# A change to a kernel

A Trainium2 kernel in raw Bass. Each change is traced through the code before it is run; then its result is given, and at the end why.

## The inputs

From the reference program:

~~~python
D_MODEL = 1024
BATCH = 1
SEQ = 512
DEPTH = 1
D_MIX = D_MODEL
D_S5 = D_MIX // 2
S5_GROUP = 16
N_S5_GROUPS = D_S5 // S5_GROUP
S5_STATE = 64
D_GDN = D_MIX - D_S5
GDN_HEAD_DIM = 128
N_GDN_HEADS = D_GDN // GDN_HEAD_DIM
CONV_WIDTH = 4
CHUNK = 64
D_IN = D_S5 + 4 * D_GDN + 2 * N_GDN_HEADS
N_EXPERT_GROUPS = 4
EXPERTS_PER_GROUP = 8
N_EXPERTS = N_EXPERT_GROUPS * EXPERTS_PER_GROUP
TOP_K_IN_GROUP = 2
D_EXPERT = D_MODEL // 4
N_MOD = 6
EPS = 1e-6
DEPTH_2 = 2
N_META = 16
BLOCK = 128
PAD = BLOCK - N_META
D_RNN = D_MODEL
LRU_BLOCKS = 8
LRU_BS = D_RNN // LRU_BLOCKS
LRU_C = 8.0
CONV_A = 4
N_Q_HEADS = 16
N_KV_HEADS = 2
HEAD_DIM = 64
Q_PER_KV = N_Q_HEADS // N_KV_HEADS
WINDOW = 128
Q_DIM = N_Q_HEADS * HEAD_DIM
KV_DIM = N_KV_HEADS * HEAD_DIM
EVEN_IN = 2 * D_RNN + Q_DIM + 2 * KV_DIM
EVEN_MIX = D_RNN + Q_DIM
D_SSM = 2 * D_MODEL
SSD_HEADDIM = 64
SSD_HEADS = D_SSM // SSD_HEADDIM
SSD_GROUPS = 8
SSD_HPG = SSD_HEADS // SSD_GROUPS
SSD_STATE = 128
CONV_C = 4
def setup_inputs(seed=0):
    out = dict(first_inputs(seed))
    for name, value in second_inputs(seed + 1).items():
        if name != "x":
            out[name + "_2"] = value
    return out
def setup_inputs(seed=0):
    import zlib
    import numpy as np
    out = dict(_drawn_inputs(seed))
    spreads = {}
    factors = {'norm1_g': 3.403,
     'lam_re': 64.0,
     'log_step': 101.464,
     's5_b_re': 158.568,
     's5_b_im': 150.832,
     's5_c_re': 167.456,
     's5_c_im': 157.536,
     'w_glu': 2.837,
     'b_glu': 64.0,
     'gdn_norm_g': 3.889,
     'l0_lru_b_a_2': 33.578,
     'l0_lru_b_x_2': 8.0,
     'l0_ffn_conv_b_2': 5.375,
     'l1_ssm_conv_b_2': 7.726,
     'l1_ffn_conv_b_2': 8.0,
     'norm2_g': 6.214,
     'lam_im': 35.304}
    for name, (base, spread) in spreads.items():
        noise = np.random.default_rng([zlib.crc32(name.encode()), seed]).standard_normal(out[name].shape)
        drawn = base * np.exp(spread * noise) if base else spread * noise
        out[name] = jnp.asarray(drawn.astype(out[name].dtype))
    for name, factor in factors.items():
        out[name] = (out[name] * factor).astype(out[name].dtype)
    return out
~~~

## The kernel

This version passes the check below. Parts that the changes do not touch are left out, as marked.

~~~python
from contextlib import ExitStack
import numpy as np
import concourse.bass as bass
from concourse import mybir
F32 = mybir.dt.float32
I32 = mybir.dt.int32
U32 = mybir.dt.uint32
ALU = mybir.AluOpType
ACT = mybir.ActivationFunctionType
AX = mybir.AxisListType.X
P = 128
WORK = 30720
# ... lines 13 to 15 left out
META = 16
T2 = SEQ + META
HALF = T2 // 2
# ... lines 19 to 22 left out
CHUNKS = SEQ // P
LEVELS = 7
EXPERTS = 32
GROUPS = 4
# ... lines 27 to 29 left out
MSTEPS = [0, 0, 0, 0] + 6 * [1, 0, 0] + [1, 1]
MSLOTS = 6
MPAIR, MWHICH, MSLOT, MBEFORE, MLOADS = [], [], [], [], []
# ... lines 33 to 50 left out
HEAD = 64
Q_TILES = Q_HEADS * HEAD // P
FF = 2816 // P
SSD_X = 16
SSD_G = 8
SSD_H = 32
CH2 = [(0, META)] + [(META + P * i, P) for i in range(4)]
WSLOTS = 4
UNIT = 16 * P
# ... lines 60 to 87 left out
PARAMS = [("c", 8), ("b_ada", 48), ("norm1_g", 8), ("norm2_g", 8), ("normf_g", 8), ("s5_d", 4), ("b_glu", 4),
# ... lines 89 to 92 left out
          ("pre2", 8), ("post2", 8), ("ssm_w", 128), ("ssm_b", 32), ("gate_norm", 16), ("d_skip", 16),
          ("dt_bias2", 32), ("a_log2", 32), ("fpre2", 8), ("fpost2", 8), ("fw2", 132), ("fb2", 44)]
PCOL, _n = {}, 0
for _name, _w in PARAMS:
    PCOL[_name] = _n
# ... lines 98 to 104 stand in the diff
    CCOL[_name] = _n
    _n += _w
NCON = _n
FAR = 1e30
def shape_constants():
    out = np.zeros((P, NCON), np.float32)
    def put(name, a):
        out[:, CCOL[name]:CCOL[name] + a.shape[-1]] = a
# ... lines 113 to 123 left out
    put("dist0", np.concatenate([far(i >= m, i - m)], 1))
    own = far(i >= j, i - j)
    put("dist1", np.concatenate([np.minimum(META + i - m, P).astype(np.float32), own], 1))
    dist = i + P - band
    put("dist2", np.concatenate([np.full((P, META), float(P), np.float32), far((dist >= 0) & (dist < P), dist)], 1))
# ... lines 129 to 134 stand in the diff
    put("out_at", (2 * token + np.arange(2 * CHUNKS)[None, :] // CHUNKS - NOWHERE).astype(np.float32))
    put("eps", np.full((P, 1), EPS, np.float32))
    return out
def program(nc, a):
    with ExitStack() as ctx:
# ... lines 140 to 142 left out
        def sem(name):
            if name not in sems:
                sems[name] = ctx.enter_context(nc.semaphore(name))
            return sems[name]
# ... lines 147 to 151 left out
        sq = sb("sq", 2, T2)
        rs = sb("rs", T2)
# ... lines 154 to 157 left out
        ps = ctx.enter_context(nc.psum_tensor("ps", [P, 8, 512], F32))
        def at(off, *shape):
            n = int(np.prod(shape))
            v = work[:, off:off + n]
            if len(shape) == 1:
                return v
            names = " ".join(f"d{i}" for i in range(len(shape)))
            return v.rearrange(f"p ({names}) -> p {names}", **{f"d{i}": s for i, s in enumerate(shape)})
        def pcol(name, i=0, n=1):
            return par[:, PCOL[name] + i:PCOL[name] + i + n]
        def ccol(name, i=0, n=1):
            return con[:, CCOL[name] + i:CCOL[name] + i + n]
        ident, ones, upto, eps = ccol("ident", 0, P), ccol("ones", 0, P), ccol("upto", 0, P), ccol("eps")
        def pair(q, half=0, n=512):
# ... lines 172 to 174 left out
        def halves(x):
            return x.rearrange("p (s n) -> p s n", s=2)
# ... lines 177 to 219 left out
        mw = [at(3 * UNIT * n, 3 * UNIT) for n in (1, 2, 3, 0)]
# ... lines 221 to 235 left out
        r32 = [at(R0 + 144 + 128 * n, CHUNKS, EXPERTS) for n in range(6)]
# ... lines 237 to 266 left out
        z2 = at(0, SSD_X, T2)
        xbc = at(8448, SSD_X + 2 * SSD_G, T2)
        st2 = at(25344, SSD_H, HEAD)
# ... lines 270 to 276 stand in the diff
        eg2 = [at_u(1024 + 512 * n, 512).rearrange("p (h n) -> p h n", h=4) for n in range(2)]
# ... lines 278 to 285 stand in the diff
            def load_unit(n, slot, waits=True):
                if waits:
                    name, count = ENDED[n - WSLOTS]
                    sp.wait_ge(sem(name), count)
                sp.dma_start(ring[:, slot, :], a["stream"][n]).then_inc(sem(f"unit_loaded{slot}"), 16)
# ... lines 291 to 294 left out
            def stream_rest(stage):
                n0, units = U0[stage] + WSLOTS, dict((s[0], s[1]) for s in STAGES)[stage] - WSLOTS
                trips = max(units, 0) // WSLOTS
                if trips > 1 and stage != "in1":
                    per = ENDED[n0][1] - ENDED[n0 - WSLOTS][1]
                    with sp.Fori(0, trips) as i:
                        for j in range(WSLOTS):
                            slot = (n0 + j) % WSLOTS
                            sp.wait_ge(sem("tile_done"), i * per + ENDED[n0 + j - WSLOTS][1])
                            sp.dma_start(ring[:, slot, :], a["stream"][i * WSLOTS + (n0 + j)]
                                         ).then_inc(sem(f"unit_loaded{slot}"), 16)
# ... lines 306 to 309 left out
            sp.dma_start(par[:, :], a["params"]).then_inc(sem("inputs_loaded"), 16)
            sp.dma_start(con[:, :], a["consts"]).then_inc(sem("inputs_loaded"), 16)
            sp.dma_start(h[:, :, META:T2], a["x_fm"]).then_inc(sem("inputs_loaded"), 16)
            stream_first("mod1")
            sp.dma_start(s5w, a["s5"]).then_inc(sem("weights_loaded"), 16)
            sp.dma_start(wgate, a["w_gates"].rearrange("p (k n) -> p k n", k=DT)).then_inc(sem("weights_loaded"), 16)
            sp.dma_start(wrouter[:, :, :], a["w_router"].rearrange("p (k n) -> p k n", k=DT)).then_inc(sem("weights_loaded"), 16)
            sp.dma_start(h[:, :, 0:META], a["meta_fm"]).then_inc(sem("weights_loaded"), 16)
            stream_rest("mod1")
            for stage in ("in1", "glu"):
                stream_first(stage)
# ... lines 321 to 335 stand in the diff
            sp.wait_ge(sem("tile_done"), Q0["out1"] + DT)
            load_expert(3)
            load_expert(4)
# ... lines 339 to 347 stand in the diff
            for p in range(2):
                sp.wait_ge(sem(f"rows_stored{p}"), 16 * (len(MSTEPS) // 2))
            for c in range(CHUNKS):
                sp.dma_start(yk[:, c, :, :], rows_out[2 * P * c:2 * P * (c + 1), :].rearrange("(p t) n -> p t n", t=2)
                             ).then_inc(sem(f"result_loaded{c // 2}"), 16)
            load_unit(U0["in0"], U0["in0"] % WSLOTS)
            sp.wait_ge(sem("moe_added"), DT)
            sp.dma_start(w_lru, a["w_lru"].rearrange("p (m k n) -> p m k n", m=2, k=LRU)).then_inc(sem("lru_loaded"), 16)
            sp.dma_start(wdt[:, :, :], a["w_dt"].rearrange("p (k n) -> p k n", k=DT)).then_inc(sem("lru_loaded"), 16)
# ... lines 357 to 360 left out
            for half, (lo, hi) in enumerate(((META, HALF), (HALF, T2))):
                for k in range(DT):
                    sp.wait_ge(sem("h_updated"), (6 + half) * DT + k + 1)
                    sp.dma_start(a["out"][:, k, lo - META:hi - META], h[:, k, lo:hi]).then_inc(sem("out_stored"), 16)
            sp.wait_ge(sem("out_stored"), 32 * DT)
# ... lines 366 to 368 left out
        def _(pe):
# ... lines 370 to 395 left out
            pe.wait_ge(sem("cz_ready"), 1)
# ... lines 397 to 429 left out
            def s5_in(j):
# ... lines 431 to 434 left out
                lo = 32 * (j % 4)
# ... lines 436 to 439 left out
            def s5_out(j):
# ... lines 441 to 443 left out
                lo = 32 * (j % 4)
# ... lines 445 to 464 left out
            unit_wait(U0["glu"])
            pe.wait_ge(sem("y5_gelu"), NS5)
# ... lines 467 to 473 stand in the diff
            pe.wait_ge(sem("silu_qkv"), 12)
            pe.wait_ge(sem("csum_read"), 1)
            for c in range(CHUNKS):
# ... lines 477 to 479 left out
                bank = 4 + 2 * (c % 2)
# ... lines 481 to 487 left out
                for hd in range(HEADS):
                    m = pe.matmul(ps[:, 2, hd * P:(hd + 1) * P], gate[:, 4 * c + hd:4 * c + hd + 1].broadcast_to([P, P]),
                                  upto, start=True, stop=True)
# ... lines 491 to 579 left out
            m.then_inc(sem("router_done"), 1)
            for c in range(CHUNKS):
                for s in range(2):
                    if c >= 1:
                        pe.wait_ge(sem("xtok_read"), 2 * c + s - 1)
# ... lines 585 to 591 stand in the diff
                              start=(j == 0), stop=(j == c))
# ... lines 593 to 599 stand in the diff
            m.then_inc(sem("places_done"), 1)
            def rows_turned(s):
                p = s % 2
# ... lines 603 to 608 left out
            def gate_up(s):
                p = s % 2
                pe.wait_ge(sem("xt_read"), s + 1)
                for n in (2 * s, 2 * s + 1):
                    if MSTEPS[s]:
                        pe.wait_ge(sem(f"over_loaded{n % 2}"), 16 * (MSTEPS[:s].count(1) + 1))
                    else:
                        pe.wait_ge(sem(f"gu_loaded{MSLOT[n]}"), 16 * MLOADS[n])
# ... lines 617 to 689 left out
                if t == 2 * LRU:
                    lru_gates(LRU - 1)
            pe.wait_ge(sem("tile_read"), q0 + 27 + 2)
# ... lines 693 to 699 stand in the diff
                lo, cnt = CH2[c]
                if n >= 2:
                    pe.wait_ge(sem("scores_read"), n - 1)
                for e in range(2):
                    rows = slice(64 * e, 64 * e + 64)
# ... lines 705 to 715 left out
            def turn(n):
# ... lines 717 to 719 left out
                if n == 0:
                    pe.wait_ge(sem("v_read"), 1)
# ... lines 722 to 876 left out
            pe.wait_ge(sem("ssm_silu"), 2 * SSD_X)
            SSD = [(c, g) for c in range(len(CH2)) for g in range(SSD_G)]
            def ssd_in(n):
                c, g = SSD[n]
# ... lines 881 to 891 stand in the diff
                for e in range(2):
                    m = pe.transpose(ps[0:cnt, b + 1, (2 + e) * P:(3 + e) * P], xbc[:, 2 * g + e, tok], ident)
                m.then_inc(sem("ssd_in_done"), 1)
            def ssd_out(n):
                c, g = SSD[n]
                lo, cnt = CH2[c]
                pe.wait_ge(sem("ssd_dve"), n + 1)
                pe.wait_ge(sem("ssd_pool"), n + 1)
                if n >= 2:
# ... lines 901 to 932 stand in the diff
        def _(act):
            def norm_squares(n, src, ready, count0, ncols):
                for k in range(DT):
# ... lines 936 to 939 left out
                    act.activation(sq[:, k % 2, 0:ncols], src(k), ACT.Square).then_inc(sem("squares_ready"), 1)
# ... lines 941 to 952 left out
            act.activation(cz[:, :, 31], pcol("c", 0, DT), ACT.Silu).then_inc(sem("cz_ready"), 1)
            norm_squares(0, lambda k: h[:, k, META:T2], lambda k: ("inputs_loaded", INPUTS), 0, SEQ)
            norm_root(0, SEQ)
            act.activation(s5s[:, 0, :], pcol("log_step", 0, 16), ACT.Exp).then_inc(sem("s5_trig"), 1)
            act.wait_ge(sem("s5_angle"), 1)
# ... lines 958 to 961 left out
            act.activation(modrow, ps[:, 3, 0:P], ACT.Copy).then_inc(sem("mod_copied"), 1)
# ... lines 963 to 970 left out
            for t in range(NS5):
                act.wait_ge(sem("tile_done"), q0 + t + 1)
                act.activation(us5[:, t, :], pair(q0 + t), ACT.Copy).then_inc(sem("tile_read"), 1)
            for j in range(16):
                q = q0 + NS5 + j
                act.wait_ge(sem("tile_done"), q + 1)
                if j < 12:
# ... lines 978 to 981 left out
                    act.activation(cbuf[j % 2][:, 3:], pair(q), ACT.Copy).then_inc(sem("tile_read"), 1)
                else:
                    act.activation(z1[:, j - 12, :], pair(q), ACT.Silu).then_inc(sem("tile_read"), 1)
# ... lines 985 to 987 left out
                if j >= 8:
                    act.wait_ge(sem("silu_qkv"), j - 7)
                    act.wait_ge(sem("squares_used"), j - 1)
                    act.activation(sq[:, j % 2, 0:SEQ], qkv[:, j - 8, :], ACT.Square).then_inc(sem("squares_ready"), 1)
# ... lines 992 to 995 left out
            act.activation(modrow, ps[:, 3, 0:P], ACT.Copy).then_inc(sem("mod_copied"), 1)
# ... lines 997 to 1000 left out
            act.activation(sp2, sp2, ACT.Exp).then_inc(sem("softplus_exp"), 1)
            act.wait_ge(sem("softplus_one"), 1)
            act.activation(sp3, sp3, ACT.Ln)
# ... lines 1004 to 1010 stand in the diff
                    act.wait_ge(sem("mix1_ready"), t)
                act.activation(sig, pair(Q0["glu"] + t), ACT.Sigmoid, bias=pcol("b_glu", t)
                               ).then_inc(sem("tile_read"), 1)
            act.wait_ge(sem("tail_arg"), 1)
            act.activation(ecs, csum, ACT.Exp)
            act.activation(egt, gtot, ACT.Exp)
            act.activation(etail, etail, ACT.Exp).then_inc(sem("gate_exps"), 1)
            for c in range(CHUNKS):
                act.wait_ge(sem("diff_ready"), c + 1)
                act.activation(dtmp, dtmp, ACT.Exp).then_inc(sem("decay_ready"), 1)
# ... lines 1021 to 1091 left out
            def tile_copy(q, out, func=ACT.Copy, scale=1.0):
                act.wait_ge(sem("tile_done"), q + 1)
                act.activation(halves(out), pair2(q), func, scale=scale).then_inc(sem("tile_read"), 1)
            def lru_functions(i):
# ... lines 1096 to 1107 left out
                act.activation(t_lru[:, b, :], t_lru[:, b, :], ACT.Sqrt).then_inc(sem("lru_root"), 1)
# ... lines 1109 to 1119 left out
            for t in range(Q_TILES):
                tile_copy(q0 + 2 * LRU + t, q_fm[:, t, :], scale=HEAD ** -0.5)
                if t == 0:
                    lru_functions(LRU - 1)
# ... lines 1124 to 1130 stand in the diff
            ATT = [(c, hp) for c in range(len(CH2)) for hp in range(Q_TILES)]
            for n in range(len(ATT) + 2):
                if n < len(ATT):
                    c, hp = ATT[n]
                    cnt, nk, b = CH2[c][1], (META, META + P, META + 2 * P, META + 2 * P, META + 2 * P)[c], n % 3
# ... lines 1136 to 1152 left out
                if n >= 2:
                    c, hp = ATT[n - 2]
                    lo, cnt = CH2[c]
# ... lines 1156 to 1229 left out
            for t in range(4):
                act.wait_ge(sem("tile_done"), q0 + t + 1)
                src = pair2(q0 + t) if t != 2 else ps[:, 4:6, 0:HALF]
                act.activation(halves(z2[:, t, :]), src, ACT.Silu).then_inc(sem("tile_read"), 1)
# ... lines 1234 to 1240 left out
            def ssm_tile(t, par):
# ... lines 1242 to 1244 left out
                act.activation(halves(pad[par][:, 3:]), pair2(q0 + par), ACT.Copy).then_inc(sem("tile_read"), 1)
# ... lines 1246 to 1259 left out
            act.activation(sb2, sb2, ACT.Exp).then_inc(sem("softplus_exp"), 1)
            act.wait_ge(sem("softplus_one"), 3)
            act.activation(sc2, sc2, ACT.Ln)
            act.activation(egt2[:, 0, :], pcol("a_log2", 0, SSD_H), ACT.Exp).then_inc(sem("softplus_ln"), 1)
            act.wait_ge(sem("tail_arg"), 2)
# ... lines 1265 to 1291 stand in the diff
        ROUND = 12582912.0
        PI_A = 6.28125
        PI_B = float(np.float32(np.floor((2 * np.pi - PI_A) * 2 ** 21) / 2 ** 21))
        PI_C = float(np.float32(2 * np.pi - PI_A - PI_B))
        @block.vector
        def _(dve):
            def ts(out, x, s1, s2, op0, op1=None):
                return dve.tensor_scalar(out, x, s1, s2, op0, op1) if op1 is not None else dve.tensor_scalar(out, x, s1, None, op0)
            def tt(out, x, y, op):
                return dve.tensor_tensor(out, x, y, op)
            def stt(out, x, s, y, op0, op1):
                return dve.scalar_tensor_tensor(out=out, in0=x, scalar=s, in1=y, op0=op0, op1=op1)
            mul, add, sub, lo_, hi_ = ALU.mult, ALU.add, ALU.subtract, ALU.min, ALU.max
            def norm_apply(n, gain, src, dst, ncols, shift=None):
# ... lines 1306 to 1309 left out
                if shift is None:
                    for k in range(DT):
                        stt(dst(k), src(k), gain(k), rs[:, 0:ncols], mul, mul).then_inc(sem("normed"), 1)
                else:
                    stt(dst(0), src(0), gain(0), rs[:, 0:ncols], mul, mul)
                    for k in range(DT):
# ... lines 1316 to 1318 left out
                        ts(dst(k), dst(k), shift(k), None, add).then_inc(sem("normed"), 1)
# ... lines 1320 to 1360 left out
            ts(S(4), S(4), -1.0, float(np.float32(np.pi / 2)), mul, add).then_inc(sem("s5_angle"), 1)
# ... lines 1362 to 1413 left out
            for tab, size in ((fine, 32), (coarse, 16)):
# ... lines 1415 to 1417 left out
                while n < size:
# ... lines 1419 to 1429 left out
                    tt(tab[0][:, :, n:2 * n], t[0], t[1], sub)
                    tt(tab[1][:, :, n:2 * n], t[2], t[3], add)
                    tt(S(15), S(17), S(18), sub)
# ... lines 1433 to 1439 stand in the diff
                dve.drain()
                stt(qkv[:, i, :], qkv[:, i, :], float(P) ** -0.5 if i < HEADS else 1.0, rs[:, 0:SEQ], mul, mul
                    ).then_inc(sem("qk_ready"), 1)
            q0 = Q0["in1"]
            for j in range(S5_TILES):
# ... lines 1445 to 1450 left out
                C, Sn = table[j % 2]
# ... lines 1452 to 1468 left out
                tt(p5[3], z5[1], C, mul).then_inc(sem("table_used"), 1)
# ... lines 1470 to 1483 left out
            stt(y5[:, 3, :], us5[:, 3, :], pcol("s5_d", 3), ps[:, 7, 0:SEQ], mul, add).then_inc(sem("y5_ready"), 1)
# ... lines 1485 to 1497 left out
            tt(sp2, sp2, sp1, lo_).then_inc(sem("softplus_arg"), 1)
# ... lines 1499 to 1510 left out
            stt(ch(gate), ch(gate), -1.0, per_head(sp4[:, 0:HEADS]), mul, mul).then_inc(sem("gate_ready"), 1)
            for t in range(NS5):
# ... lines 1513 to 1519 stand in the diff
            tt(etail, gtot, csum, sub).then_inc(sem("tail_arg"), 1)
            dve.wait_ge(sem("gate_exps"), 1)
# ... lines 1522 to 1524 left out
            for c in range(CHUNKS):
# ... lines 1526 to 1532 left out
                ts(dtmp, dtmp, 0.0, None, lo_).then_inc(sem("diff_ready"), 1)
                dve.wait_ge(sem("turned"), c + 1)
                bank = 4 + 2 * (c % 2)
                tt(kb_g[:, c], heads(bank), per_tok(bcs), mul)
                tt(k_tail[:, c], heads(bank), per_tok(etail), mul)
                tt(v_b[:, c], heads(bank + 1), per_tok(beta), mul).then_inc(sem("turned_read"), 1)
# ... lines 1539 to 1595 left out
            dve.wait_ge(sem("router_done"), 1)
# ... lines 1597 to 1613 left out
            tt(r4[1], lg, over(r1[0], GROUPS), sub).then_inc(sem("choice_arg"), 1)
# ... lines 1615 to 1623 left out
            first_max(r32[0], EXPERTS, "exp_rank", r1[2], r32[1], r32[4], r1[1])
            dve.drain()
            stt(r32[2], r32[1], -2.0 * FAR, r32[0], mul, add)
            dve.drain()
# ... lines 1628 to 1634 stand in the diff
            ts(r1[5], r1[6], 1.0, None, add)
            dve.drain()
            tt(r1[4], r1[4], r1[5], mul)
            dve.drain()
            dve.reciprocal(r1[7], r1[4])
# ... lines 1640 to 1694 left out
            dve.drain().then_inc(sem("slots_ready"), 1)
# ... lines 1696 to 1835 left out
            def conv_dyn(out, buf, taps, cols, n_cols, bias, i):
                n = taps - 1
                col = lambda c: par[:, bass.ds(i + c, 1)]
# ... lines 1839 to 1860 left out
            with dve.Fori(0, SSD_X) as i:
                for j in range(2):
                    dve.wait_ge(sem("tile_read"), i * 2 + (q0 + j + 3))
                    conv_dyn(xbc[:, bass.ds(i * 2 + j, 1), :].rearrange("p o n -> p (o n)"), pad[j], CONV_C,
                             PCOL["ssm_w"] + j, 2 * SSD_X, PCOL["ssm_b"] + j, i * 2).then_inc(sem("ssm_conv"), 1)
# ... lines 1866 to 1878 left out
            tt(sa2, sa2, tail2, mul).then_inc(sem("softplus_one"), 1)
# ... lines 1880 to 1884 left out
            stt(da2, dt2, -1.0, chunks(egt2[:, 0, :]), mul, mul).then_inc(sem("gate_ready"), 1)
# ... lines 1886 to 1891 left out
            ts(tail2, tail2, 0.0, None, lo_).then_inc(sem("tail_arg"), 1)
            SSD = [(c, g) for c in range(nc5) for g in range(SSD_G)]
            def ssd_mask(n):
                c, g = SSD[n]
# ... lines 1896 to 1911 stand in the diff
                        m = stt(st[:, e, :], st[:, e, :], egt2[:, c, head:head + 1], new[:, e, :], mul, add)
                else:
                    m = dve.tensor_copy(st, new)
                m.then_inc(sem("st2_ready"), 1)
                dve.drain().then_inc(sem("ssd_out_read"), 1)
            dve.wait_ge(sem("gate_exps"), 2)
            for n in range(len(SSD) + 2):
                if n < len(SSD):
                    c, g = SSD[n]
                    (lo, cnt), b = CH2[c], n % 2
                    dve.wait_ge(sem("ssd_in_done"), n + 1)
# ... lines 1923 to 1957 stand in the diff
                C, Sn = (x.rearrange("p (a b) -> p a b", b=32) for x in table[j % 2])
                t1, t2 = (x.rearrange("p (a b) -> p a b", b=32) for x in tabt)
                f = [x[:, j, :].unsqueeze(1).broadcast_to([P, 16, 32]) for x in fine]
                g = [x[:, j, :].unsqueeze(2).broadcast_to([P, 16, 32]) for x in coarse]
# ... lines 1962 to 1971 left out
            for v in range(LEVELS):
                mask = ccol("levels", v * P, P).unsqueeze(1).broadcast_to([P, HEADS, P])
                for c in range(CHUNKS):
# ... lines 1975 to 1980 left out
                    pool.tensor_tensor(a_lev[:, c], amat[:, c], mask, ALU.mult).then_inc(sem("level_ready"), 1)
# ... lines 1982 to 2003 left out
            for s in range(len(MSTEPS)):
# ... lines 2005 to 2007 left out
                if s + 2 < len(MSTEPS) and MSTEPS[s + 2]:
                    pool.wait_ge(sem("dn_done"), MBEFORE[2 * s + 4] + 1)
                    if MSTEPS[s + 1]:
                        pool.wait_ge(sem("over_loaded0"), 16 * MSTEPS[:s + 2].count(1))
                        pool.wait_ge(sem("over_loaded1"), 16 * MSTEPS[:s + 2].count(1))
# ... lines 2013 to 2016 left out
            for n in range(len(CH2) * Q_TILES):
                c, hp = n // Q_TILES, n % Q_TILES
                cnt = CH2[c][1]
                if n == 0:
                    pool.wait_ge(sem("lru_out"), LRU)
                if n >= 3:
# ... lines 2023 to 2040 stand in the diff
def _blocks(w, order=None):
    k, m = w.shape[0] // P, w.shape[1] // P
    b = w.reshape(k, P, m, P).transpose(2, 0, 1, 3)
# ... lines 2044 to 2073 left out
    return np.concatenate([_columns(t) for t in w], 1)
def _params(a):
    pairs = np.array([t for i in range(FF) for t in (i, FF + i)])
    rows = lambda v: np.broadcast_to(np.asarray(v).reshape(1, -1), (P, np.asarray(v).size))
# ... lines 2078 to 2097 left out
    return np.concatenate([values[name] for name, _ in PARAMS], 1)
# ... lines 2099 to 2141 left out
~~~

## The check

Each version is built for the chip and then run in the instruction-level simulator with its race detector on. The run must end, and the outputs must be finite and agree with the reference within bounds. A version can fail by a data race, a semaphore race, a deadlock, NaN or inf, wrong values, a read of memory that it has not written, or a refusal by the build. The simulator fills memory that was never written with NaN and refuses most reads of bytes that still belong to an earlier tile.

## Change 1, to the kernel above

~~~diff
--- before.py
+++ after.py
@@ -98,7 +98,7 @@
     _n += _w
 NPAR = _n
 CONSTS = [("ident", P), ("ones", P), ("upto", P), ("levels", LEVELS * P), ("dist1", META + P), ("dist2", META + 2 * P),
-          ("dist0", META), ("strict", P), ("grp_rank", GROUPS), ("exp_rank", EXPERTS), ("col", P), ("tok_at", 2 * CHUNKS),
+          ("dist0", META), ("strict", P), ("grp_rank", GROUPS), ("exp_rank", EXPERTS), ("col", P), ("pick", 2 * SSD_G - 1), ("tok_at", 2 * CHUNKS),
           ("out_at", 2 * CHUNKS), ("row", 1), ("eps", 1), ("ln", 1)]
 CCOL, _n = {}, 0
 for _name, _w in CONSTS:
@@ -129,6 +129,7 @@
     put("grp_rank", np.broadcast_to(GROUPS - np.arange(GROUPS, dtype=np.float32), (P, GROUPS)))
     put("exp_rank", np.broadcast_to(EXPERTS - np.arange(EXPERTS, dtype=np.float32), (P, EXPERTS)))
     put("row", i.astype(np.float32))
+    put("pick", np.broadcast_to((np.arange(2 * SSD_G - 1) == SSD_G - 1).astype(np.float32), (P, 2 * SSD_G - 1)))
     put("col", np.broadcast_to(np.arange(P, dtype=np.float32), (P, P)))
     token = i + P * (np.arange(2 * CHUNKS) % CHUNKS)[None, :]
     put("tok_at", (token - NOWHERE).astype(np.float32))
@@ -270,7 +271,6 @@
         T0 = 27392
         xdd = at(T0, 2, 4, HEAD)
         b_tok = at(T0 + 512, 2, P)
-        cbm = at(T0 + 768, 2, P)
         dt2, da2, cs2, gt2_, tail2, egt2, sa2, sb2, sc2 = [at(T0 + 1024 + 160 * n, len(CH2), SSD_H) for n in range(9)]
         at_u = lambda off, n: uf[:, off:off + n]
         decay2 = [at_u(512 * n, 512).rearrange("p (h n) -> p h n", h=4) for n in range(2)]
@@ -278,8 +278,9 @@
         cdec = [at_u(2048 + 512 * n, 512).rearrange("p (h n) -> p h n", h=4) for n in range(2)]
         xdt = [at_u(3072 + 256 * n, 256).rearrange("p (h n) -> p h n", h=4) for n in range(2)]
         m2_out = at(16896, DT, T2)
-        gsq = [sq[:, e, :] for e in range(2)]
-        groot = [at_u(T2 * n, T2) for n in range(2)]
+        gsq = [sq[:, n, 0:2 * P].rearrange("p (e n) -> p e n", e=2) for n in range(2)]
+        gsum = [(6, 0), (7, 0), (6, META), (7, P), (6, META + P)]
+        groot = rs[0:SSD_G, :]
         block = ctx.enter_context(nc.Block())
         @block.sync
         def _(sp):
@@ -321,15 +322,21 @@
                 stream_rest(stage)
             stream_first("out1")
             assert U0["in0"] % WSLOTS == 3
-            def load_expert(n):
+            def load_gate_up(n):
                 slot, before = MSLOT[n], MBEFORE[n]
-                rows = a["experts"][MWHICH[n] * P:(MWHICH[n] + 1) * P, :]
                 if before is not None:
                     sp.wait_ge(sem("gu_done"), before + 1)
-                sp.dma_start(mw[slot][:, 0:2 * UNIT], rows[:, 0:2 * UNIT]).then_inc(sem(f"gu_loaded{slot}"), 16)
+                sp.dma_start(mw[slot][:, 0:2 * UNIT], a["experts"][MWHICH[n] * P:(MWHICH[n] + 1) * P, 0:2 * UNIT]
+                             ).then_inc(sem(f"gu_loaded{slot}"), 16)
+            def load_down(n):
+                slot, before = MSLOT[n], MBEFORE[n]
                 if before is not None:
                     sp.wait_ge(sem("dn_done"), before + 1)
-                sp.dma_start(mw[slot][:, 2 * UNIT:], rows[:, 2 * UNIT:]).then_inc(sem(f"dn_loaded{slot}"), 16)
+                sp.dma_start(mw[slot][:, 2 * UNIT:], a["experts"][MWHICH[n] * P:(MWHICH[n] + 1) * P, 2 * UNIT:]
+                             ).then_inc(sem(f"dn_loaded{slot}"), 16)
+            def load_expert(n):
+                load_gate_up(n)
+                load_down(n)
             sp.wait_ge(sem("mix1_ready"), 8)
             for n in range(3):
                 load_expert(n)
@@ -339,9 +346,12 @@
             sp.wait_ge(sem("xtok_stored"), 16 * CHUNKS)
             sp.wait_ge(sem("moves_ready"), 2)
             load_expert(5)
-            for n in range(6, 2 * len(MSTEPS)):
-                if not MSTEPS[n // 2]:
-                    load_expert(n)
+            for s in range(3, len(MSTEPS)):
+                if not MSTEPS[s]:
+                    load_gate_up(2 * s)
+                    load_gate_up(2 * s + 1)
+                    load_down(2 * s)
+                    load_down(2 * s + 1)
             sp.wait_ge(sem("dn_done"), len(MSTEPS) - 1)
             for n in range(U0["in0"] + 1, U0["in0"] + WSLOTS):
                 load_unit(n, n % WSLOTS)
@@ -467,7 +477,7 @@
             for t in range(NS5):
                 out_tile(Q0["glu"] + t, U0["glu"], 4 * t, [y5[:, k, :] for k in range(NS5)], SEQ, Q0["glu"] + t + 1)
             pe.wait_ge(sem("gate_ready"), 1)
-            pe.wait_ge(sem("beta_ready"), 1)
+            pe.wait_ge(sem("cz_ready"), 2)
             pe.matmul(ps[:, 3, 448:464], upto, gate, start=True, stop=True)
             pe.matmul(ps[:, 3, 480:496], ones, gate, start=True, stop=True).then_inc(sem("csum_done"), 1)
             pe.wait_ge(sem("qk_ready"), 8)
@@ -585,7 +595,7 @@
                     for k in range(4):
                         m = pe.transpose(ps[:, 2 + s, k * P:(k + 1) * P], u[:, 4 * s + k, c * P:(c + 1) * P], ident)
                     m.then_inc(sem("xtok_done"), 1)
-            pe.wait_ge(sem("chosen_ready"), 1)
+            pe.wait_ge(sem("slots_ready"), 1)
             for c in range(CHUNKS):
                 for j in range(c + 1):
                     pe.matmul(ps[:, 1, 32 * c:32 * c + 32], ones if j < c else ccol("strict", 0, P), r32[5][:, j, :],
@@ -593,7 +603,7 @@
             for j in range(CHUNKS):
                 m = pe.matmul(ps[:, 1, 128:160], ones, r32[5][:, j, :], start=(j == 0), stop=(j == CHUNKS - 1))
             m.then_inc(sem("places_done"), 1)
-            pe.wait_ge(sem("slots_ready"), 1)
+            pe.wait_ge(sem("slots_ready"), 2)
             for n in range(2 * CHUNKS):
                 m = pe.matmul(ps[:, 7, 0:2 * len(MSTEPS)], slot_row[:, n, :],
                               slot_is[:, n].rearrange("p t s -> p (t s)"), start=(n == 0), stop=(n == 2 * CHUNKS - 1))
@@ -693,7 +703,7 @@
             pe.wait_ge(sem("lru_sig"), LRU)
             for c, (lo, n) in enumerate(CH2):
                 m = pe.transpose(ps[0:n, 4 + c // 4, c % 4 * P:(c % 4 + 1) * P], v_fm[:, lo:lo + n], ident)
-            m.then_inc(sem("v_turned"), 1)
+            m.then_inc(sem("router_done"), 1)
             ATT = [(c, hp) for c in range(len(CH2)) for hp in range(Q_TILES)]
             def scores(n):
                 c, hp = ATT[n]
@@ -881,11 +891,12 @@
                 lo, cnt = CH2[c]
                 tok = slice(lo, lo + cnt)
                 if n >= 2:
-                    pe.wait_ge(sem("ssd_diff"), n - 1)
+                    pe.wait_ge(sem("ssd_decay"), n - 1)
+                    pe.wait_ge(sem("ssd_dve"), n - 1)
                 b = 2 * (n % 2)
                 for e in range(4):
-                    pe.matmul(ps[:, b, P * e:P * e + cnt], da2[0:cnt, c, 4 * g + e:4 * g + e + 1].broadcast_to([cnt, P]),
-                              upto[0:cnt, 0:cnt], start=True, stop=True)
+                    pe.transpose(ps[:, b, P * e:P * e + cnt], cs2[0:cnt, c, 4 * g + e:4 * g + e + 1].broadcast_to([cnt, P]),
+                                 ident[0:cnt, 0:cnt])
                 B, C = xbc[:, SSD_X + g, tok], xbc[:, SSD_X + SSD_G + g, tok]
                 pe.matmul(ps[0:cnt, b + 1, 0:cnt], B, C, start=True, stop=True)
                 pe.transpose(ps[0:cnt, b + 1, P:2 * P], B, ident)
@@ -901,32 +912,44 @@
                     pe.wait_ge(sem("ssd_out_read"), n - 1)
                 if c:
                     pe.wait_ge(sem("st2_ready"), n - SSD_G + 1)
-                for e in range(4):
-                    out = ps[64 * (e % 2):64 * (e % 2) + 64, 4 + n % 2, P * (e // 2):P * (e // 2) + cnt]
-                    pe.matmul(out, xdt[n % 2][0:cnt, e, :], decay2[n % 2][0:cnt, e, 0:cnt], start=True, stop=(c == 0),
-                              tile_position=(0, 64 * (e % 2)))
-                    if c:
-                        pe.matmul(out, st2[:, 4 * g + e, :], cdec[n % 2][:, e, 0:cnt], start=False, stop=True,
-                                  tile_position=(0, 64 * (e % 2)))
-                pe.matmul(ps[:, 6 + n % 2, 0:256], b_tok[0:cnt, n % 2, :], xdd[0:cnt, n % 2].rearrange("p h n -> p (h n)"),
+                b = 256 * (n % 2)
+                for pair in range(2):
+                    for part in range(2 if c else 1):
+                        for e in (2 * pair, 2 * pair + 1):
+                            out = ps[64 * (e % 2):64 * (e % 2) + 64, 4, b + P * pair:b + P * pair + cnt]
+                            if part == 0:
+                                pe.matmul(out, xdt[n % 2][0:cnt, e, :], decay2[n % 2][0:cnt, e, 0:cnt], start=True, stop=(c == 0),
+                                          tile_position=(0, 64 * (e % 2)))
+                            else:
+                                pe.matmul(out, st2[:, 4 * g + e, :], cdec[n % 2][:, e, 0:cnt], start=False, stop=True,
+                                          tile_position=(0, 64 * (e % 2)))
+                pe.matmul(ps[:, 5, b:b + 256], b_tok[0:cnt, n % 2, :], xdd[0:cnt, n % 2].rearrange("p h n -> p (h n)"),
                           start=True, stop=True).then_inc(sem("ssd_out_done"), 1)
+            def group_sums(n):
+                c, g = SSD[n]
+                cnt, (bank, col) = CH2[c][1], gsum[c]
+                pe.wait_ge(sem("group_squares"), n + 1)
+                for e in range(2):
+                    m = pe.matmul(ps[0:SSD_G, bank, col:col + cnt], ccol("pick", SSD_G - 1 - g, SSD_G),
+                                  gsq[n % 2][:, e, 0:cnt], start=(g == 0 and e == 0), stop=(g == SSD_G - 1 and e == 1))
+                m.then_inc(sem("group_sums"), 1)
             ssd_in(0)
-            for n in range(len(SSD) + 1):
+            for n in range(len(SSD) + 4):
                 if n + 1 < len(SSD):
                     ssd_in(n + 1)
-                if n:
+                if 1 <= n <= len(SSD):
                     ssd_out(n - 1)
+                if n >= 4:
+                    group_sums(n - 4)
+            pe.wait_ge(sem("group_inverse"), 1)
+            pe.wait_ge(sem("ssd_out_read"), len(SSD))
             for g in range(SSD_G):
-                pe.wait_ge(sem("group_squares"), 2 * g + 2)
                 if g >= 2:
-                    pe.wait_ge(sem("group_root"), g - 1)
-                if g < 2:
-                    pe.wait_ge(sem("ssd_diff"), len(SSD))
-                for e in range(2):
-                    for s in range(2):
-                        m = pe.matmul(ps[:, 2 * (g % 2) + s, 0:HALF], ones, gsq[e][:, s * HALF:(s + 1) * HALF],
-                                      start=(e == 0), stop=(e == 1))
-                m.then_inc(sem("group_sums"), 1)
+                    pe.wait_ge(sem("mix2_ready"), 2 * (g - 1))
+                for s in range(2):
+                    m = pe.matmul(ps[:, 4 + 2 * (g % 2) + s, 0:HALF], ident[0:SSD_G, g:g + 1].broadcast_to([SSD_G, P]),
+                                  groot[:, s * HALF:(s + 1) * HALF], start=True, stop=True)
+                m.then_inc(sem("group_spread"), 1)
             out_product("out2", [xbc[:, k, :] for k in range(SSD_X)], ("mix2_ready", SSD_X), 8)
             ffn("up2", "down2", 10, 8 * DT)
         @block.scalar
@@ -1004,7 +1027,7 @@
             act.activation(sp4[:, 0:HEADS], pcol("a_log", 0, HEADS), ACT.Exp).then_inc(sem("softplus_ln"), 1)
             act.activation(beta.rearrange("p (c h) -> p c h", c=CHUNKS),
                            ps[:, 3, 384:416].rearrange("p (c h) -> p c h", c=CHUNKS)[:, :, HEADS:8], ACT.Sigmoid
-                           ).then_inc(sem("beta_ready"), 1)
+                           ).then_inc(sem("cz_ready"), 1)
             for t in range(NS5):
                 act.wait_ge(sem("tile_done"), Q0["glu"] + t + 1)
                 if t:
@@ -1124,7 +1147,7 @@
             for t in range(2):
                 tile_copy(q0 + 24 + t, k_fm[:, t, :])
             tile_copy(q0 + 26, v_fm)
-            act.wait_ge(sem("v_turned"), 1)
+            act.wait_ge(sem("router_done"), 2)
             act.activation(v_tok[0:META, 0, :], ps[0:META, 4, 0:P], ACT.Copy)
             act.activation(v_tok[:, 1:4, :], ps[:, 4, P:].rearrange("p (c n) -> p c n", c=3), ACT.Copy)
             act.activation(v_tok[:, 4, :], ps[:, 5, 0:P], ACT.Copy).then_inc(sem("v_read"), 1)
@@ -1265,27 +1288,38 @@
             act.activation(tail2, tail2, ACT.Exp)
             act.activation(egt2, gt2_, ACT.Exp).then_inc(sem("gate_exps"), 1)
             SSD = [(c, g) for c in range(len(CH2)) for g in range(SSD_G)]
-            for n, (c, g) in enumerate(SSD):
-                cnt = CH2[c][1]
-                bank = ps[:, 2 * (n % 2), :].rearrange("p (h n) -> p h n", h=4)
-                act.wait_ge(sem("ssd_in_done"), n + 1)
+            def group_square(n):
+                (lo, cnt), g = CH2[SSD[n][0]], SSD[n][1]
+                act.wait_ge(sem("gated"), n + 1)
                 if n >= 2:
-                    act.wait_ge(sem("ssd_pool"), n - 1)
-                act.activation(eg2[n % 2][:, :, 0:cnt], bank[:, :, 0:cnt], ACT.Exp).then_inc(sem("ssd_eg"), 1)
-                act.wait_ge(sem("ssd_diff"), n + 1)
-                d = decay2[n % 2][0:cnt, :, 0:cnt]
-                act.activation(d, d, ACT.Exp).then_inc(sem("ssd_decay"), 1)
-            for g in range(SSD_G):
-                for e in range(2):
-                    act.wait_ge(sem("gated"), 2 * g + e + 1)
-                    if g:
-                        act.wait_ge(sem("group_sums"), g)
-                    act.activation(gsq[e], xbc[:, 2 * g + e, :], ACT.Square).then_inc(sem("group_squares"), 1)
-                act.wait_ge(sem("group_sums"), g + 1)
-                if g >= 2:
-                    act.wait_ge(sem("mix2_ready"), 2 * (g - 1))
-                act.activation(halves(groot[g % 2]), ps[:, 2 * (g % 2):2 * (g % 2) + 2, 0:HALF], ACT.Sqrt, bias=eps,
-                               scale=1.0 / (2 * P)).then_inc(sem("group_root"), 1)
+                    act.wait_ge(sem("group_sums"), n - 1)
+                act.activation(gsq[n % 2][:, :, 0:cnt], xbc[:, 2 * g:2 * g + 2, lo:lo + cnt], ACT.Square
+                               ).then_inc(sem("group_squares"), 1)
+            for n in range(len(SSD) + 3):
+                if n < len(SSD):
+                    c, g = SSD[n]
+                    cnt, b = CH2[c][1], n % 2
+                    act.wait_ge(sem("ssd_in_done"), n + 1)
+                    if n >= 2:
+                        act.wait_ge(sem("ssd_out_done"), n - 1)
+                    bank = ps[:, 2 * b, :].rearrange("p (h n) -> p h n", h=4)
+                    d = decay2[b][0:cnt, :, 0:cnt]
+                    for e in range(4):
+                        act.activation(d[:, e, :], bank[0:cnt, e, 0:cnt], ACT.Relu, scale=-1.0,
+                                       bias=cs2[0:cnt, c, 4 * g + e:4 * g + e + 1])
+                    if c:
+                        act.activation(eg2[b][:, :, 0:cnt], bank[:, :, 0:cnt], ACT.Exp).then_inc(sem("ssd_eg"), 1)
+                    act.activation(b_tok[0:cnt, b, :], ps[0:cnt, 2 * b + 1, P:2 * P], ACT.Copy)
+                    act.drain()
+                    act.activation(d, d, ACT.Exp, scale=-1.0).then_inc(sem("ssd_decay"), 1)
+                if n >= 3:
+                    group_square(n - 3)
+            act.wait_ge(sem("group_sums"), len(SSD))
+            for c, (lo, cnt) in enumerate(CH2):
+                bank, col = gsum[c]
+                m = act.activation(groot[:, lo:lo + cnt], ps[0:SSD_G, bank, col:col + cnt], ACT.Sqrt,
+                                   bias=eps[0:SSD_G, :], scale=1.0 / (2 * P))
+            m.then_inc(sem("v_read"), 1)
             product_out("out2", m2_out, 8)
             ffn("up2", "down2", 10, 1)
         INV_2PI = float(np.float32(1 / (2 * np.pi)))
@@ -1433,7 +1467,7 @@
                     ts(S(16), S(19), 2.0, None, mul)
                     n *= 2
                 dve.drain()
-            dve.drain().then_inc(sem("powers_ready"), 1)
+            dve.drain().then_inc(sem("s5_angle"), 1)
             def head_normed(i):
                 dve.wait_ge(sem("l2_read"), i + 1)
                 dve.reciprocal(rs[:, 0:SEQ], rs[:, 0:SEQ])
@@ -1513,7 +1547,7 @@
                 dve.wait_ge(sem("tile_read"), Q0["glu"] + t + 3)
                 tt(mix[:, t, :], y5[:, t, :], sig, mul).then_inc(sem("mix1_ready"), 1)
             dve.wait_ge(sem("csum_done"), 1)
-            dve.wait_ge(sem("beta_ready"), 1)
+            dve.wait_ge(sem("cz_ready"), 2)
             dve.tensor_copy(csum, ps[:, 3, 448:464])
             dve.tensor_copy(gtot, ps[:, 3, 480:496]).then_inc(sem("csum_read"), 1)
             dve.drain()
@@ -1628,7 +1662,7 @@
             first_max(r32[2], EXPERTS, "exp_rank", r1[3], r32[3], r32[4], r1[1])
             tt(r1[6], r1[3], r1[2], sub).then_inc(sem("choice_arg"), 1)
             dve.drain()
-            tt(r32[5], r32[1], r32[3], add).then_inc(sem("chosen_ready"), 1)
+            tt(r32[5], r32[1], r32[3], add).then_inc(sem("slots_ready"), 1)
             dve.wait_ge(sem("choice_exp"), 1)
             dve.tensor_reduce(r1[4], r4[1], AX, add)
             dve.wait_ge(sem("choice_exp"), 2)
@@ -1896,16 +1930,17 @@
                 cnt, b = CH2[c][1], n % 2
                 dve.wait_ge(sem("ssd_decay"), n + 1)
                 d = decay2[b][0:cnt, :, 0:cnt]
-                tt(d, d, cbm[0:cnt, b, 0:cnt].unsqueeze(1).broadcast_to([cnt, 4, cnt]), mul).then_inc(sem("ssd_dve"), 1)
+                tt(d, d, ps[0:cnt, 2 * b + 1, 0:cnt].unsqueeze(1).broadcast_to([cnt, 4, cnt]), mul).then_inc(sem("ssd_dve"), 1)
             def ssd_result(n):
                 c, g = SSD[n]
                 (lo, cnt), b = CH2[c], n % 2
                 dve.wait_ge(sem("ssd_out_done"), n + 1)
                 st = st2[:, 4 * g:4 * g + 4, :]
-                new = ps[:, 6 + b, 0:256].rearrange("p (h n) -> p h n", h=4)
+                new = ps[:, 5, 256 * b:256 * (b + 1)].rearrange("p (h n) -> p h n", h=4)
                 for e in range(2):
                     x = xbc[:, 2 * g + e, lo:lo + cnt]
-                    stt(x, x, pcol("d_skip", 2 * g + e), ps[:, 4 + b, P * e:P * e + cnt], mul, add)
+                    m = stt(x, x, pcol("d_skip", 2 * g + e), ps[:, 4, 256 * b + P * e:256 * b + P * e + cnt], mul, add)
+                m.then_inc(sem("ssd_y"), 1)
                 if c:
                     for e in range(4):
                         head = 4 * g + e
@@ -1923,35 +1958,29 @@
                     if n >= 2:
                         dve.wait_ge(sem("ssd_out_done"), n - 1)
                     bank = ps[:, 2 * b + 1, :]
-                    tt(cbm[0:cnt, b, 0:cnt], bank[0:cnt, 0:cnt], upto[0:cnt, 0:cnt], mul)
-                    dve.tensor_copy(b_tok[0:cnt, b, :], bank[0:cnt, P:2 * P])
+                    tt(bank[0:cnt, 0:cnt], bank[0:cnt, 0:cnt], upto[0:cnt, 0:cnt], mul)
                     tt(xdt[b][0:cnt], bank[0:cnt, 2 * P:].rearrange("p (h n) -> p h n", h=4),
                        dt2[0:cnt, c, 4 * g:4 * g + 4].unsqueeze(2).broadcast_to([cnt, 4, HEAD]), mul
                        ).then_inc(sem("ssd_xdt"), 1)
-                    dve.wait_ge(sem("ssd_eg"), n + 1)
-                    d = decay2[b][0:cnt, :, 0:cnt]
-                    for e in range(4):
-                        m = ts(d[:, e, :], ps[0:cnt, 2 * b, P * e:P * e + cnt], cs2[0:cnt, c, 4 * g + e:4 * g + e + 1],
-                               0.0, sub, lo_)
-                    m.then_inc(sem("ssd_diff"), 1)
+                if n == 1:
+                    dve.drain()
                 if 1 <= n <= len(SSD):
                     ssd_mask(n - 1)
                 if n >= 2:
                     ssd_result(n - 2)
-            for t in range(SSD_X):
-                tt(xbc[:, t, :], xbc[:, t, :], z2[:, t, :], mul).then_inc(sem("gated"), 1)
+            dve.wait_ge(sem("v_read"), 2)
+            dve.reciprocal(groot, groot).then_inc(sem("group_inverse"), 1)
             for g in range(SSD_G):
-                dve.wait_ge(sem("group_root"), g + 1)
-                dve.reciprocal(groot[g % 2], groot[g % 2])
-                dve.drain()
+                dve.wait_ge(sem("group_spread"), g + 1)
                 for e in range(2):
-                    x = xbc[:, 2 * g + e, :]
-                    stt(x, x, pcol("gate_norm", 2 * g + e), groot[g % 2], mul, mul).then_inc(sem("mix2_ready"), 1)
+                    x = halves(xbc[:, 2 * g + e, :])
+                    stt(x, x, pcol("gate_norm", 2 * g + e), ps[:, 4 + 2 * (g % 2):6 + 2 * (g % 2), 0:HALF], mul, mul
+                        ).then_inc(sem("mix2_ready"), 1)
             edge(8, m2_out, lambda k: pcol("post2", k), lambda k: pcol("fpre2", k))
             ffn("up2", 10, 2, 1, None)
         @block.gpsimd
         def _(pool):
-            pool.wait_ge(sem("powers_ready"), 1)
+            pool.wait_ge(sem("s5_angle"), 2)
             for j in range(S5_TILES):
                 if j >= 2:
                     pool.wait_ge(sem("table_used"), j - 1)
@@ -2023,18 +2052,26 @@
                     pool.wait_ge(sem("prob_turned"), n - 2)
                 pool.tensor_tensor(prob[0:cnt, n % 3, :, 0], ccol("strict", 0, 1)[0:cnt, :].broadcast_to([cnt, 2]),
                                    pcol("sinks", 2 * hp, 2)[0:cnt, :], ALU.subtract).then_inc(sem("sinks_placed"), 1)
-            for n in range(len(CH2) * SSD_G):
-                c, g = n // SSD_G, n % SSD_G
-                (lo, cnt), b = CH2[c], n % 2
+            for n in range(len(CH2) * SSD_G + 2):
+                if n < len(CH2) * SSD_G:
+                    c, g = n // SSD_G, n % SSD_G
+                    (lo, cnt), b = CH2[c], n % 2
+                    if n >= 2:
+                        pool.wait_ge(sem("ssd_out_done"), n - 1)
+                    pool.wait_ge(sem("ssd_xdt"), n + 1)
+                    m = pool.tensor_tensor(xdd[0:cnt, b], xdt[b][0:cnt], tail2[0:cnt, c, 4 * g:4 * g + 4].unsqueeze(2).broadcast_to(
+                        [cnt, 4, HEAD]), ALU.mult)
+                    if c:
+                        pool.wait_ge(sem("ssd_eg"), n - SSD_G + 1)
+                        C = xbc[:, SSD_X + SSD_G + g, lo:lo + cnt]
+                        m = pool.tensor_tensor(cdec[b][:, :, 0:cnt], eg2[b][:, :, 0:cnt], C.unsqueeze(1).broadcast_to([P, 4, cnt]),
+                                               ALU.mult)
+                    m.then_inc(sem("ssd_pool"), 1)
                 if n >= 2:
-                    pool.wait_ge(sem("ssd_out_done"), n - 1)
-                pool.wait_ge(sem("ssd_xdt"), n + 1)
-                pool.tensor_tensor(xdd[0:cnt, b], xdt[b][0:cnt], tail2[0:cnt, c, 4 * g:4 * g + 4].unsqueeze(2).broadcast_to(
-                    [cnt, 4, HEAD]), ALU.mult)
-                pool.wait_ge(sem("ssd_eg"), n + 1)
-                C = xbc[:, SSD_X + SSD_G + g, lo:lo + cnt]
-                pool.tensor_tensor(cdec[b][:, :, 0:cnt], eg2[b][:, :, 0:cnt], C.unsqueeze(1).broadcast_to([P, 4, cnt]),
-                                   ALU.mult).then_inc(sem("ssd_pool"), 1)
+                    (lo, cnt), g = CH2[(n - 2) // SSD_G], (n - 2) % SSD_G
+                    pool.wait_ge(sem("ssd_y"), n - 1)
+                    x = xbc[:, 2 * g:2 * g + 2, lo:lo + cnt]
+                    pool.tensor_tensor(x, x, z2[:, 2 * g:2 * g + 2, lo:lo + cnt], ALU.mult).then_inc(sem("gated"), 1)
 def _units(blocks):
     n = len(blocks) // 16
     return blocks.reshape(n, 16, P, P).transpose(0, 2, 1, 3).reshape(n, P, UNIT)
~~~

### Trace

1. Hunks in order.
   - Constants: `pick` (15 columns) is added to `CONSTS` and filled.
   - Buffers: `cbm` goes. `gsq` becomes two views of `sq`, `gsum` names columns of PSUM banks 6 and 7, and `groot` is `rs[0:8]`.
   - sync: expert loads are split and reordered.
   - Semaphores merged: `beta_ready` into `cz_ready`, `chosen_ready` into `slots_ready`, `v_turned` into `router_done`, `powers_ready` into `s5_angle`. The new root signal uses `v_read`.
   - PE `ssd_in`: waits `ssd_decay` and `ssd_dve`; transposes `cs2` into bank `2*(n%2)`.
   - PE `ssd_out`: outputs move from banks 4/5 and 6/7 to halves of bank 4 and halves of bank 5. `group_sums` and the spread are new.
   - ACT: Relu, Exp, a `b_tok` copy, group squares and one root at the end.
   - DVE: masks in PSUM, reads banks 4 and 5, and applies the gate norm from PSUM.
   - Pool: gates each chunk with `z2`.

2. Constants. `pick` has a one at column 7. The slice `ccol("pick", 7 - g, 8)` puts that one at local column g, so each group's sum lands on output partition g. For g=0 the slice is 7..14, for g=7 it is 0..7; both lie inside 15 columns. The data comes with `consts`, loaded at the start. Closed.

3. Expert loads. In the loop from `s = 3`, both gate/up loads of a pair now precede both down loads. Does an earlier gate/up load wait on something a later down load enables? `load_gate_up(2*s+1)` waits `gu_done` of an earlier step (`before + 1`). The `MBEFORE` lines are left out, but that user lies two or three light steps back, and its loads were issued earlier. No cycle appears in the printed lines.

4. Merged semaphores. `cz_ready`: ACT increments at the start (1) and after beta (2); PE waits 1, later 2, and DVE waits 2. `router_done`: PE increments twice; DVE waits 1, ACT waits 2. `slots_ready`: DVE increments with `r32[5]`, then with the later drain; PE waits 1 and 2. `s5_angle`: DVE increments 1 and 2; ACT waits 1, Pool waits 2. `v_read`: ACT increments twice; PE waits 1, DVE waits 2. Each has one incrementing engine, so each count names one event, on the printed lines.

5. `ssd_in`. Trip n=2 reuses banks 0 and 1 after `ssd_decay` 1 and `ssd_dve` 1. The first follows ACT's reads of trip 0: Relu, Exp and `b_tok` precede the Exp that increments, with a drain between. The second follows DVE's `xdt` read and mask of trip 0. Trip 39 waits for 38 on both. Reuse closes. The transpose of `cs2[0:cnt, ...].broadcast_to([cnt, P])` gives [128, cnt] with row values cs_q, and the fp32 input fits the fp32 output. The wait that orders PE after the write of `cs2` is not among the printed lines; it may lie in the omitted part.

6. Decay values. Relu(-cs_q + cs_k), then Exp with scale -1, gives exp(min(cs_q - cs_k, 0)), the old value. `eg2` is written only for c≥1, and Pool reads it only there, waiting `ssd_eg >= n - 7`; trip 8 waits 1, the first increment. Closed.

7. Banks read by two engines after `ssd_in`. Take n=0, bank 1. After `ssd_in_done` 1, DVE runs `tt(bank[0:cnt, 0:cnt], ...)`, which reads and writes bank 1, then reads it for `xdt`. ACT, behind the same wait, runs four Relus on bank 0 and then `act.activation(b_tok[0:cnt, b, :], ps[0:cnt, 2 * b + 1, P:2 * P], ACT.Copy)`, a read of bank 1. Does anything order them? ACT waits only for `ssd_in_done` and, from n=2, `ssd_out_done`. DVE waits for the same two. No semaphore runs between them. The columns differ, but the Trainium skill's PSUM page says that different engines touching one bank and quadrant at once collide even at disjoint columns, reads against reads included. The removed code had DVE read all of bank `2b+1`, and made DVE wait `ssd_eg` before it read ACT's bank `2b`. This is an unordered bank conflict, from the first trip.

8. `ssd_out` halves. `b = 256 * (n % 2)`: trip n writes bank 4 columns b..b+255 and bank 5 likewise. Guard for n≥2: `ssd_out_read >= n - 1`, which means `ssd_result(n-2)` has ended. Is `ssd_result(n-1)` ordered too? DVE trip 2 runs `ssd_mask(1)`, which raises `ssd_dve` to 2, then `ssd_result(0)`. PE's `ssd_out(1)` needs `ssd_dve` 2 and `ssd_pool` 2 and has no `ssd_out_read` wait. It can write bank 4 columns 256.. while DVE reads bank 4 columns 0.. in `ssd_result(0)`. A middle trip: `ssd_out(20)` starts on `ssd_dve` 21, just as DVE goes on to `ssd_result(19)`, which reads banks 4 and 5; the guard covers only trip 18. The last trip, 39, has the same overlap with 38. Before, trips of opposite parity used separate banks 4/5 and 6/7. So this is a second conflict, on PE writes against DVE reads, in every adjacent pair.

9. Accumulation in those banks. Within bank 4 each pair finishes both parts before the next `start=True`; column tiles 0 and 64 are different quadrants. A later start clears bits and not data, by the skill's PSUM page, so the half still unread keeps its values. The numbers would hold if the access times did not meet.

10. DVE visibility. `ssd_mask(0)` in trip 1 reads PSUM written in trip 0; `if n == 1: dve.drain()` stands between. For n=2, `ssd_mask(1)` reads what trip 1 wrote before that same drain. From n=3 the drain ending `ssd_result` serves. Closed.

11. Gate and squares. Pool's gating waits `ssd_y >= n - 1`, the count after `ssd_result(n-2)` has written x. ACT waits `gated`, and reuses `gsq` after `group_sums >= n - 1`. PE's `group_sums(n-4)` needs squares from ACT trip n-1, which needs `ssd_out_done` n-2, already issued. No cycle. Chunks finish their 16 accumulations in order, so bank 6's later starts harm nothing; columns end at 272.

12. Spread. `groot` is written for all 528 columns by ACT, then `v_read` 2, the reciprocal, `group_inverse`, and PE. Banks 4 to 7 are free by `ssd_out_read` 40 and the root's completion. Trip g=2 waits `mix2_ready` 2. Closed.

13. Weighing. The merged counters, loads and new sums hold on the printed lines. Two bank conflicts remain. ACT against DVE on bank `2b+1` comes first, at n=0; PE against DVE on banks 4 and 5 follows from trip 1. Neither pair has an ordering wait on any schedule, so the race detector is expected to stop the run on a PSUM bank conflict.

Verdict before the run: it fails with a data race (chance of passing: 13 in 100).

### Result

The version failed with a data race.

~~~text
PsumBankConflict: PSUM bank conflict (core 0): Activation READ(ps) and the earlier DVE READ(ps) both use PSUM bank 1, partitions 0-31, and nothing orders them: the earlier instruction is DVE instruction #1531 and engine Activation is only synchronized with DVE instructions through #1529.
Prior Instruction I-13091 : DVE TensorTensor out=[dt.float32@u_set+3072:[[4224, 16], [1, 256]]] in=[dt.float32@ps_set+768:[[4096, 16], [1, 256]], dt.float32@work_set+28416:[[30720, 16], [1, 4], [0, 64]]] op=AluOpType.mult  update:S[ssd_xdt]++1
Current Instruction I-9838 : ACT Activation out=[dt.float32@work_set+27904:[[30720, 16], [1, 128]]] in=[dt.float32@ps_set+640:[[4096, 16], [1, 128]], 0, 1, 0] func=ActivationFunctionType.Copy 
~~~

## Trying a fix

Step 7 found this fault: Activation I-9838 is trip 0's `b_tok` copy in bank 1, and DVE I-13091 (#1531) is the `xdt` read that increments `ssd_xdt`; Activation is synchronized only through #1529. Step 8's slip on banks 4 and 5 is mended too.

~~~diff
--- before.py
+++ after.py
@@ -909,6 +909,6 @@
                 pe.wait_ge(sem("ssd_dve"), n + 1)
                 pe.wait_ge(sem("ssd_pool"), n + 1)
-                if n >= 2:
-                    pe.wait_ge(sem("ssd_out_read"), n - 1)
+                if n:
+                    pe.wait_ge(sem("ssd_out_read"), n)
                 if c:
                     pe.wait_ge(sem("st2_ready"), n - SSD_G + 1)
@@ -1310,4 +1310,5 @@
                     if c:
                         act.activation(eg2[b][:, :, 0:cnt], bank[:, :, 0:cnt], ACT.Exp).then_inc(sem("ssd_eg"), 1)
+                    act.wait_ge(sem("ssd_xdt"), n + 1)
                     act.activation(b_tok[0:cnt, b, :], ps[0:cnt, 2 * b + 1, P:2 * P], ACT.Copy)
                     act.drain()
~~~

`ssd_xdt` n+1 follows DVE's trip-n accesses to the bank; the mask waits for `ssd_decay` n+1, after ACT's copy. `ssd_out_read` n ends `ssd_result(n-1)` before trip n writes banks 4 and 5. Neither wait closes a cycle: DVE trip n needs at most `ssd_decay` n, and `ssd_result(n-1)` needs only `ssd_out(n-1)`. No space changes. A fault in the new group sums or the final norm could still be hidden, but those paths count out, so passing is likely. Chance of passing: 86 in 100.

The patched version passed the check.

The pass confirms the build and the run under the race detector, not a chip. Together the waits cure both conflicts; neither hunk was run alone. "`ssd_result(n-1)` needs only `ssd_out(n-1)`" is false: it stands behind `ssd_mask(n)`, which waits for `ssd_decay` n+1; no cycle follows. Given up are the overlap of ACT's `b_tok` copy with DVE's trip-n reads of bank `2b+1`, and that of `ssd_out(n)` with `ssd_result(n-1)`. Bank `4 + n % 2`, outputs in its first 256 columns and state in the rest, would permit the second overlap.

## Why change 1 failed

The rule is the PSUM page's: two engines may not use one bank and quadrant unordered, even for reads of different columns. Before the change DVE alone read bank `2b+1`, `b_tok` included, and alternate trips of `ssd_out` used different banks.

A chip would be harmed when the accesses overlap: the Trainium skill measured ScalarE read against VectorE read as `PSUM_COLLISION` with wrong data.

The trace in hindsight. The forecast before the run was right. Step 7 decided it: it named the reported pair at n=0. Step 5 lists an Exp among ACT's reads of trip 0, but the `eg2` Exp runs only when `c` is not 0, which leaves that step's result unchanged.

Step 8's second conflict, PE's `ssd_out(n)` against DVE's `ssd_result(n-1)` in banks 4 and 5, was not shown by a run; it rests on the printed lines.

Steps 3, 4 and 5 rested partly on left-out lines (`MBEFORE`, other uses of the merged semaphores, the order after the `cs2` write). The patched version keeps those lines, which settles them for the simulator only.

To carry over. When a PSUM read moves from one engine to another, list every engine that touches the same quadrant of that bank and find an ordering between each pair, even for reads of disjoint columns. When outputs of alternate trips are packed into one bank, check that the reuse guard covers the adjacent trip too.
